# A change to a kernel

A Trainium2 kernel in raw Bass. Each change is traced through the code before it is run; then its result is given, and at the end why.

## The inputs

From the reference program:

~~~python
D_MODEL = 1024
BATCH = 1
SEQ = 1024
DEPTH = 1
DEC_BATCH = 1
DEC_SEQ = 64
PAST_LEN = 256
CHUNK = 64
Q_BLOCK = 128
N_HEADS = 8
HEAD_DIM = 64
ATTN_WIDTH = N_HEADS * HEAD_DIM
N_IDX_HEADS = 8
IDX_DIM = 64
TOPK_MAX = 256
GMLP_GROUPS = 4
GMLP_GROUP_DIM = 128
GMLP_WIDTH = GMLP_GROUPS * GMLP_GROUP_DIM
GMLP_CHUNK = 128
MIX_WIDTH = ATTN_WIDTH + GMLP_WIDTH
IN_SIZES = (ATTN_WIDTH, ATTN_WIDTH, ATTN_WIDTH, N_IDX_HEADS * IDX_DIM, IDX_DIM, N_IDX_HEADS, GMLP_WIDTH, GMLP_WIDTH)
IN_WIDTH = sum(IN_SIZES)
N_MEM = 256
MEM_HEADS = 4
MEM_HEAD_DIM = 128
MEM_WIDTH = MEM_HEADS * MEM_HEAD_DIM
D_FF = 4 * D_MODEL
EPS = 1e-6
LN_EPS = 1e-5
kernel_name = "hybrid_dsa_gmlp_stream_step"
_drawn_inputs = setup_inputs
def setup_inputs(seed: int = 0) -> dict:
    key = jax.random.key(seed)
    ks = jax.random.split(key, 32)
    f32 = jnp.float32
    nrm = lambda k, shape, scale: (jax.random.normal(k, shape, f32) * scale)
    gain = lambda k, shape: 1.0 + 0.01 * jax.random.normal(k, shape, f32)
    return {
        "x_prompt": nrm(ks[0], (BATCH, SEQ, D_MODEL), 1.0),
        "x_sample": nrm(ks[1], (DEC_BATCH, DEC_SEQ, D_MODEL), 1.0),
        "cache_attn_k": nrm(ks[2], (DEPTH, DEC_BATCH, PAST_LEN, N_HEADS, HEAD_DIM), 1.0),
        "cache_attn_v": nrm(ks[3], (DEPTH, DEC_BATCH, PAST_LEN, N_HEADS, HEAD_DIM), 1.0),
        "cache_idx_k": nrm(ks[4], (DEPTH, DEC_BATCH, PAST_LEN, IDX_DIM), 1.0),
        "cache_mem_k": nrm(ks[5], (DEPTH, DEC_BATCH, N_MEM, MEM_HEADS, MEM_HEAD_DIM), 1.0),
        "cache_mem_v": nrm(ks[6], (DEPTH, DEC_BATCH, N_MEM, MEM_HEADS, MEM_HEAD_DIM), 1.0),
        "mem_prompt": nrm(ks[7], (BATCH, N_MEM, D_MODEL), 1.0),
        "g_mix_pre": gain(ks[8], (DEPTH, D_MODEL)),
        "w_in": nrm(ks[9], (DEPTH, D_MODEL, IN_WIDTH), D_MODEL ** -0.5),
        "ln_gmlp_g": gain(ks[10], (DEPTH, GMLP_WIDTH)),
        "ln_gmlp_b": nrm(ks[11], (DEPTH, GMLP_WIDTH), 0.02),
        "w_s": nrm(ks[12], (DEPTH, GMLP_GROUPS, GMLP_CHUNK, GMLP_CHUNK), GMLP_CHUNK ** -0.5),
        "b_s": nrm(ks[13], (DEPTH, GMLP_GROUPS, GMLP_CHUNK), 0.1),
        "w_o": nrm(ks[14], (DEPTH, MIX_WIDTH, D_MODEL), MIX_WIDTH ** -0.5),
        "g_mix_post": gain(ks[15], (DEPTH, D_MODEL)),
        "g_mem_kv": gain(ks[16], (DEPTH, D_MODEL)),
        "w_mk": nrm(ks[17], (DEPTH, D_MODEL, MEM_WIDTH), D_MODEL ** -0.5),
        "w_mv": nrm(ks[18], (DEPTH, D_MODEL, MEM_WIDTH), D_MODEL ** -0.5),
        "g_mem_pre": gain(ks[19], (DEPTH, D_MODEL)),
        "w_mq": nrm(ks[20], (DEPTH, D_MODEL, MEM_WIDTH), D_MODEL ** -0.5),
        "w_mo": nrm(ks[21], (DEPTH, MEM_WIDTH, D_MODEL), MEM_WIDTH ** -0.5),
        "g_mem_post": gain(ks[22], (DEPTH, D_MODEL)),
        "g_ffn_pre": gain(ks[23], (DEPTH, D_MODEL)),
        "w1": nrm(ks[24], (DEPTH, D_MODEL, D_FF), D_MODEL ** -0.5),
        "w2": nrm(ks[25], (DEPTH, D_FF, D_MODEL), D_FF ** -0.5),
        "g_ffn_post": gain(ks[26], (DEPTH, D_MODEL)),
    }
def setup_inputs(seed=0):
    import zlib
    import numpy as np
    out = dict(_drawn_inputs(seed))
    spreads = {}
    factors = {'ln_gmlp_g': 5.442,
     'ln_gmlp_b': 2.755,
     'g_mix_post': 7.839,
     'g_mem_kv': 5.705,
     'g_mem_pre': 8.0,
     'g_mem_post': 8.0,
     'g_ffn_pre': 8.0,
     'g_ffn_post': 8.0}
    for name, (base, spread) in spreads.items():
        noise = np.random.default_rng([zlib.crc32(name.encode()), seed]).standard_normal(out[name].shape)
        drawn = base * np.exp(spread * noise) if base else spread * noise
        out[name] = jnp.asarray(drawn.astype(out[name].dtype))
    for name, factor in factors.items():
        out[name] = (out[name] * factor).astype(out[name].dtype)
    return out
~~~

## The kernel

This version passes the check below. Parts that the changes do not touch are left out, as marked.

~~~python
import concourse.bass as bass
from concourse import mybir
from contextlib import ExitStack
F32 = mybir.dt.float32
F32R = mybir.dt.float32r
BF16 = mybir.dt.bfloat16
I32 = mybir.dt.int32
ALU = mybir.AluOpType
ACT = mybir.ActivationFunctionType
AX = mybir.AxisListType
P = 128
D = 1024
KD = D // P
SEQ, DEC, PAST = 1024, 64, 256
T = SEQ + DEC
NP = SEQ // P
NT = NP + 1
# ... lines 18 to 22 left out
DFF = 4 * D
CHUNK = 64
# ... lines 25 to 34 left out
LIM = [P * (i + 1) for i in range(NP)] + [SKEYS]
MOFF = [sum(LIM[:i]) for i in range(NT)]
# ... lines 37 to 40 left out
W = 1024
AHEAD = 4
def rows_of(t):
    return DEC if t == NP else P
def tok(t):
    return slice(t * P, t * P + rows_of(t))
class Memory:
    def __init__(self, nc, at):
        self.nc, self.at = nc, at
    def put(self, name, shape, dtype=F32):
        size = mybir.dt.size(dtype)
        for n in shape[1:]:
            size *= n
        t = self.nc.alloc_sbuf_tensor_at(name, shape, dtype, offset=self.at)
        self.at = (self.at + size + 31) // 32 * 32
        return t
class Core:
    pass
class WeightStream:
    def __init__(self, c):
        self.loaded = [c.sem(f"w_loaded{i}") for i in range(2)]
        self.hi_done, self.lo_done, self.used = c.sem("w_hi_done"), c.sem("w_lo_done"), c.sem("w_used")
        self.first = 0
    def place(self, m, tag, slots=4):
# ... lines 65 to 70 stand in the diff
            sync.wait_ge(self.hi_done, g + off - 1)
            sync.wait_ge(self.lo_done, g + off - 1)
        dst = self.raw[:, g % 2, :]
        if len(src.shape) == 3:
            k, w = src.shape[1], src.shape[2]
            dst = self.raw[:, g % 2, 0:k * w].rearrange("p (k n) -> p k n", k=k)
        sync.dma_start(dst, src).then_inc(self.loaded[g % 2], 16)
    def split_hi(self, act, n, slot, used=None, off=0, width=W):
        g = self.first + n
        act.wait_ge(self.loaded[g % 2], off * 8 + 16 * (g // 2 + 1))
        if used is not None:
            act.wait_ge(self.used, self.first + used + off)
        act.activation(self.hi[:, slot, 0:width], self.raw[:, g % 2, 0:width], ACT.Copy).then_inc(self.hi_done, 1)
    def split_lo(self, pool, n, slot, off=0, width=W):
        g = self.first + n
        pool.wait_ge(self.hi_done, g + 1 + off)
        pool.tensor_tensor(self.lo[:, slot, 0:width], self.raw[:, g % 2, 0:width],
                           self.hi[:, slot, 0:width].bitcast(F32), ALU.subtract).then_inc(self.lo_done, 1)
    def split_both(self, pool, n, slot):
        g = self.first + n
        pool.wait_ge(self.loaded[g % 2], 16 * (g // 2 + 1))
        pool.tensor_copy(self.hi[:, slot, :], self.raw[:, g % 2, :]).then_inc(self.hi_done, 1)
        self.split_lo(pool, n, slot)
    def wait(self, pe, n, off=0):
        pe.wait_ge(self.hi_done, self.first + n + 1 + off)
        pe.wait_ge(self.lo_done, self.first + n + 1 + off)
    def wait_used(self, eng, n, off=0):
# ... lines 98 to 108 stand in the diff
    for k in range(len(xh)):
        for n, (x, w) in enumerate(((xh, wh), (xl, wh), (xh, wl))):
            last = pe.matmul(out, x[k], w[k], start=(k == 0 and n == 0), stop=(k == len(xh) - 1 and n == 2))
    return last
def by_features(w, o=0, n=4):
    return [w.rearrange("(k p) n -> p k n", p=P)[:, :, o + j * P:o + (j + 1) * P] for j in range(n)]
def by_rows(w, o=0):
    return [w.rearrange("(k p) n -> p k n", p=P)[:, 2 * q:2 * q + 2, o:o + 512] for q in range(4)]
def three_banks(ps, rows, bank, dst):
    yield ps[rows, bank:bank + 2, 0:384], dst[:, 0:768].rearrange("p (b n) -> p b n", b=2)
    yield ps[rows, bank + 2, 0:320], dst[:, 768:1088]
def halves(cols):
    return [cols] if cols <= 512 else [cols // 2] * 2
def norm_inputs(c, m):
    nc, ps = c.nc, c.ps
    XBUFS = 4
    xin = m.put("n_xin", [P, XBUFS, D])
    xn = m.put("n_xn", [P, 2, D])
    sq = m.put("n_sq", [P, D])
    g = m.put("n_g", [P, 2, D])
# ... lines 129 to 136 left out
    tr_done, hi_done, lo_done = sem("n_tr_done"), sem("n_hi_done"), sem("n_lo_done")
    ahead_at = [2, 4, 6, 8]
    assert len(ahead_at) == AHEAD
    def src(t):
        if t < NP:
            return c.x_prompt[0, tok(t), :]
# ... lines 143 to 145 left out
    def dst(hi, t):
        if t < NT:
            return (c.hth if hi else c.htl)[:, :, tok(t)]
        return (c.mth if hi else c.mtl)[:, :, (t - NT) * P:(t - NT + 1) * P]
    def pt(t):
        return ps[:, 2 * (t % 2):2 * (t % 2) + 2, :].rearrange("p b (k q) -> p (b k) q", q=P)
    with nc.Block() as block:
        @block.sync
        def _(sync):
            for t in range(N):
# ... lines 156 to 159 left out
                if t in ahead_at:
                    n = ahead_at.index(t)
                    c.w.load(sync, n, by_features(c.w_in[0], C_IQ)[n])
# ... lines 163 to 166 left out
        def _(pool):
# ... lines 168 to 172 left out
            for t in range(N):
                r = rows(t)
                pool.wait_ge(sq_done, t + 1)
                pool.tensor_scalar(ms[0:r, t:t + 1], ss[0:r, t:t + 1], 1.0 / D, EPS, ALU.mult, ALU.add).then_inc(ms_done, 1)
                pool.wait_ge(ms_done, t + 1)
                pool.tensor_tensor(rs[0:r, t:t + 1], ms[0:r, t:t + 1], c.neg_half[0:r, 0:1], ALU.pow).then_inc(rs_done, 1)
                if t - 2 in ahead_at:
                    c.w.split_lo(pool, ahead_at.index(t - 2), ahead_at.index(t - 2))
        @block.scalar
        def _(act):
# ... lines 183 to 190 left out
            for t in range(N):
# ... lines 192 to 194 left out
                act.activation(dst(True, t), pt(t)[:, :, 0:rows(t)], ACT.Copy).then_inc(hi_done, 1)
                if t in ahead_at:
                    c.w.split_hi(act, ahead_at.index(t), ahead_at.index(t))
        @block.vector
        def _(dve):
# ... lines 200 to 210 left out
            for t in range(N):
                if t + 1 < N:
                    scale(t + 1)
                dve.wait_ge(hi_done, t + 1)
                dve.tensor_tensor(dst(False, t), pt(t)[:, :, 0:rows(t)], dst(True, t).bitcast(F32),
                                  ALU.subtract).then_inc(lo_done, 1)
        @block.tensor
        def _(pe):
            pe.wait_ge(c.const_done, 3)
            for t in range(N):
                r = rows(t)
                pe.wait_ge(xn_done, t + 1)
                if t >= 2:
                    pe.wait_ge(lo_done, t - 1)
# ... lines 225 to 227 left out
def index_scores(c, m):
    nc, ps, sem = c.nc, c.ps, c.sem
# ... lines 230 to 241 left out
    tiles = by_features(c.w_in[0], C_IQ) + [c.w_in[0].rearrange("(k p) n -> p k n", p=P)[:, :, C_IK:C_IK + IKW]] + by_rows(c.w_mk[0]) + by_rows(c.w_mv[0])
    widths = [W] * 4 + [KD * IKW] + [W] * 8
# ... lines 244 to 246 left out
    with nc.Block() as block:
        @block.sync
        def _(sync):
            sync.dma_start(cik[:], c.cache_idx_k[0, 0].rearrange("(b p) e -> p b e", p=P)).then_inc(cache_in, 16)
            for n in range(AHEAD, NW):
                c.w.load(sync, n, tiles[n])
# ... lines 253 to 259 left out
            for n, tile in enumerate(by_features(c.w_in[0], C_Q)):
                c.w.load(sync, NW + n, tile)
# ... lines 262 to 265 left out
        def _(pool):
            for n in range(AHEAD, NW):
                c.w.split_lo(pool, n, n % 4, width=widths[n])
            c.w.wait_used(pool, NW)
            for n in range(AHEAD):
                c.w.split_both(pool, NW + n, n)
        @block.scalar
        def _(act):
            def split(n):
                c.w.split_hi(act, n, n % 4, n - 3 if n >= 4 else None, width=widths[n])
# ... lines 276 to 308 left out
            for u, (i, h) in enumerate(units):
# ... lines 310 to 320 left out
        def _(dve):
            for j in range(4):
                for hh in range(2):
                    r, o = slice(64 * hh, 64 * hh + 64), slice(64 - 64 * hh, 128 - 64 * hh)
                    hi = list(three_banks(ps, r, 3 * (j % 2), iq[r, 2 * j + hh, :]))
                    lo = list(three_banks(ps, r, 3 * (j % 2), iq[o, 2 * j + hh, :]))
                    for q in range(2):
                        dve.wait_ge(iq_hi, 4 * j + 2 * hh + q + 1)
                        dve.tensor_tensor(lo[q][1], hi[q][0], hi[q][1].bitcast(F32), ALU.subtract).then_inc(iq_lo, 1)
# ... lines 330 to 337 left out
            for u, (i, h) in enumerate(units):
# ... lines 339 to 350 left out
        def _(pe):
            for j in range(4):
# ... lines 353 to 355 left out
                gemm_features(c, pe, j, 3 * (j % 2)).then_inc(c.w.used, 1)
# ... lines 357 to 362 left out
            gemm_features(c, pe, 0, 0, IKW).then_inc(c.w.used, 1)
            def mkv_product(u):
# ... lines 365 to 370 left out
                slot = [(5 + 4 * out + k // 2) % 4 for k in range(KD)]
                cols = [slice(512 * (k % 2), 512 * (k % 2) + 512) for k in range(KD)]
                ms_ = slice(mt * P, (mt + 1) * P)
                last = gemm_tokens(pe, ps[:, 6 + u % 2, :], [c.mth[:, k, ms_] for k in range(KD)], [c.mtl[:, k, ms_] for k in range(KD)],
                            [c.w.hi[:, slot[k], cols[k]] for k in range(KD)], [c.w.lo[:, slot[k], cols[k]] for k in range(KD)])
                last.then_inc(mkv_mm if mt == 0 else c.w.used, 1 if mt == 0 else 4)
# ... lines 377 to 388 left out
            for u, (i, h) in enumerate(units):
# ... lines 390 to 393 left out
                for b, n in enumerate(halves(LIM[i])):
                    for q, keys in enumerate((ikh, ikl)):
                        last = pe.matmul(ps[0:r, 2 * (u % 3) + b, 0:n], iq[:, h, tok(i)], keys[:, k0 + b * n:k0 + b * n + n],
# ... lines 397 to 402 left out
def project_select(c, m, scratch):
    nc, ps, sem = c.nc, c.ps, c.sem
# ... lines 405 to 410 left out
    early = Memory(nc, scratch.at)
# ... lines 412 to 417 left out
    assert early.at <= scratch.at
# ... lines 419 to 428 left out
    tiles = [t for o in (C_Q, C_K, C_ZU) for t in by_features(c.w_in[0], o)] + [t for o in (C_V, C_ZV) for t in by_rows(c.w_in[0], o)]
# ... lines 430 to 435 left out
    def store_to(kind, t):
# ... lines 437 to 439 left out
        return (o[0][0, 0, tok(t)] if t < NP else o[1][0, 0]).rearrange("t h d -> t (h d)")
    with nc.Block() as block:
        @block.sync
        def _(sync):
            sync.dma_start(wsn, c.w_s[0].rearrange("g i j -> i g j")).then_inc(ws_in, 16)
            sync.dma_start(stage[:, 0:2, :], c.cache_attn_k[0, 0].rearrange("(b p) h d -> p b (h d)", p=P)).then_inc(cache_in, 16)
# ... lines 446 to 452 stand in the diff
                    store_range = range(0, NT)
                elif n == NW - 1:
                    store_range = range(NT, len(nat))
                else:
# ... lines 457 to 470 left out
        def _(pool):
            for n in range(AHEAD, NW):
                if n == AHEAD:
# ... lines 474 to 476 left out
                c.w.split_lo(pool, n, n % 4)
# ... lines 478 to 498 left out
        def _(act):
# ... lines 500 to 511 left out
            for j, i in enumerate(SEL):
# ... lines 513 to 519 left out
            for n in range(12):
                feature_tile(n)
                c.w.split_hi(act, n + 4, n % 4, n + 1)
            act.wait_ge(wtr_done, 1)
            act.activation(wst[:].rearrange("p g i -> p (g i)"), ps[:, WS_BANK, :], ACT.Copy).then_inc(wst_done, 1)
            for e, (kind, t) in enumerate(nat):
                if kind == "k":
                    for n in {0: (16, ), 1: (17, ), 2: (18, ), 3: (19, )}.get(t, ()):
                        c.w.split_hi(act, n, n % 4, 16)
# ... lines 529 to 546 left out
        def _(pe):
            evac = [0]
            for n in range(12):
# ... lines 550 to 559 left out
                gemm_features(c, pe, n % 4, 3 * (n % 2)).then_inc(c.w.used, 1)
# ... lines 561 to 574 left out
            for e, (kind, t) in enumerate(nat):
# ... lines 576 to 586 left out
                first = 12 if kind == "v" else 16
                if t == 0:
                    for q in range(4):
                        c.w.wait(pe, first + q)
                last = gemm_tokens(pe, ps[0:r, 6 + e % 2, :], [c.hth[:, k, tok(t)] for k in range(KD)], [c.htl[:, k, tok(t)] for k in range(KD)],
                                   [c.w.hi[:, k // 2, 512 * (k % 2):512 * (k % 2) + 512] for k in range(KD)],
                                   [c.w.lo[:, k // 2, 512 * (k % 2):512 * (k % 2) + 512] for k in range(KD)])
                if (kind, t) == ("v", NP):
                    last.then_inc(c.w.used, 4)
# ... lines 596 to 603 left out
            pe.sem_inc(c.w.used, 4)
        @block.vector
        def _(dve):
# ... lines 607 to 611 left out
            for i in reversed(range(NP)):
                late = c.mask[0:CHUNK, MOFF[i] + LIM[i] - CHUNK:MOFF[i] + LIM[i]]
                if i in SEL:
                    dve.memset(late, LEAST).then_inc(init_done, 1)
                else:
# ... lines 617 to 619 left out
                    dve.memset(late, MASKED).then_inc(init_done, 1)
# ... lines 621 to 652 left out
            for first, end in ((1, HIGH), (HIGH, 32)):
                with dve.Fori(first, end) as i:
# ... lines 655 to 658 left out
                if end == HIGH:
                    dve.sem_inc(high_used, 1)
# ... lines 661 to 680 left out
            for t in range(NT):
# ... lines 682 to 686 left out
                u = c.cat[:, NG:2 * NG, tok(t)]
                dve.tensor_tensor(u, s, u, ALU.mult).then_inc(gated, 1)
    c.w.end(NW)
class Loop:
    def __init__(self, sem, per, base=32):
        self.sem, self.per, self.base = sem, per, base
    def wait(self, eng, p, n):
        eng.wait_ge(self.sem, p * self.per + (self.base + n))
class Stacks:
    def __init__(self, c, m, gate):
        self.c, self.gate = c, gate
        self.kh = m.put("h_kh", [P, 2, KEYS], F32R)
        self.kl = m.put("h_kl", [P, 2, KEYS], F32R)
        self.qs = m.put("h_qs", [P, 2, T], F32R)
        self.hi, self.lo = (Loop(c.sem("h_stack_" + n), 6) for n in ("hi", "lo"))
# ... lines 702 to 706 left out
    def make_hi(self, p, hh, n, copy):
        k, q, r, o = self.parts(p, hh)
        if n < 2:
            copy(self.kh[64 * n:64 * n + 64, hh, :], k).then_inc(self.hi.sem, 1)
        else:
            copy(self.qs[r, hh, :], q).then_inc(self.hi.sem, 1)
    def make_lo(self, pool, p, hh, n):
        k, q, r, o = self.parts(p, hh)
        if n < 2:
            pool.tensor_tensor(self.kl[64 * n:64 * n + 64, hh, :], k, self.kh[r, hh, :].bitcast(F32), ALU.subtract).then_inc(self.lo.sem, 1)
        else:
            pool.tensor_tensor(self.qs[o, hh, :], q, self.qs[r, hh, :].bitcast(F32), ALU.subtract).then_inc(self.lo.sem, 1)
    def make_his(self, pool, p, hh):
        for n in range(3):
            self.hi.wait(pool, p, 3 * hh + n)
            pool.sem_inc(self.gate, 1)
            self.make_hi(p, hh, n, pool.tensor_copy)
    def make_los(self, pool, p, hh):
        for n in range(3):
            self.hi.wait(pool, p, 3 * hh + 3)
            self.lo.wait(pool, p, 3 * hh + n)
            pool.sem_inc(self.gate, 1)
            self.make_lo(pool, p, hh, n)
def attend_heads(c, m):
    nc, ps, sem = c.nc, c.ps, c.sem
    pts_out, gate = (sem("h_" + n) for n in ("pts_out", "gate"))
    stacks = Stacks(c, m, gate)
    kh, kl, qs, stack_hi, stack_lo = stacks.kh, stacks.kl, stacks.qs, stacks.hi, stacks.lo
# ... lines 735 to 755 left out
    with nc.Block() as block:
        @block.sync
        def _(sync):
            for s in loops:
                sync.sem_inc(s.sem, s.base)
            with sync.Fori(0, NG) as p:
# ... lines 762 to 767 left out
                sync.dma_start(c.w.raw[:, 1, :], c.w_o[0, bass.ds(p * P, P), :]).then_inc(wo_in.sem, 16)
        @block.scalar
        def _(act):
            def leave(p, u):
                hh, i = u // NT, u % NT
                pv_done.wait(act, p, OUTS * (hh - 1) + i // 2 + 1)
                for n, blocks in enumerate(groups[i]):
# ... lines 775 to 778 left out
                    if i < NP:
                        act.activation(pt[:, blocks[0]:blocks[0] + k, tok(i)], ps[:, b, 0:k * P].rearrange("p (k q) -> p k q", k=k), ACT.Copy).then_inc(tr_out.sem, 1)
# ... lines 781 to 792 left out
            with act.Fori(0, NG) as p:
                for u in range(U + 4):
                    if 1 <= u <= 3:
                        if u == 1:
                            qk_done.wait(act, p, 0)
                            act.sem_inc(gate, 1)
# ... lines 799 to 801 left out
                    for hh in range(2):
                        for x, tile in enumerate((3, 7, 8)):
# ... lines 804 to 813 left out
        def _(pool):
            def split(p):
                tile = bass.ds(p, 1)
                raw = c.w.raw[:, 1:2, :]
                wo_in.wait(pool, p, 16)
                stack_lo.wait(pool, p, 6)
                pool.sem_inc(gate, 1)
                pool.tensor_copy(c.w.hi[:, tile, :], raw).then_inc(wo_hi.sem, 1)
                wo_hi.wait(pool, p, 1)
                pool.sem_inc(gate, 1)
                pool.tensor_tensor(c.w.lo[:, tile, :], raw, c.w.hi[:, tile, :].bitcast(F32), ALU.subtract).then_inc(wo_lo.sem, 1)
# ... lines 825 to 834 left out
        def _(dve):
# ... lines 836 to 838 left out
            with dve.Fori(0, NG) as p:
                for u in range(U + 1):
                    if u < U:
# ... lines 842 to 847 left out
                        dve.sem_inc(gate, 1)
# ... lines 849 to 863 left out
        def _(pe):
            def transposes(p, u):
# ... lines 866 to 868 left out
                for n, blocks in enumerate(groups[i]):
                    q = turn(u) + n
                    tr_out.wait(pe, p, q - 1)
                    if i == NP:
                        pe.sem_inc(gate, 1)
                    for x, j in enumerate(blocks):
# ... lines 875 to 894 left out
            with pe.Fori(0, NG) as p:
                for u in range(U + 3):
                    if u < U:
# ... lines 898 to 906 left out
                        for b, n in enumerate(halves(LIM[i])):
                            for q, keys in enumerate((kh, kl)):
                                last = pe.matmul(ps[0:r, 2 * (u % 2) + b, 0:n], qs[:, hh, tok(i)], keys[:, hh, k0 + b * n:k0 + b * n + n],
                                                 start=(q == 0), stop=(q == 1))
                        last.then_inc(qk_done.sem, 1)
                    if u >= 3 and ((u - 3) % NT % 2 == 1 or (u - 3) % NT == NP):
                        output(p, u - 3)
# ... lines 914 to 923 stand in the diff
        self.ss, self.ms, self.rs = (m.put(tag + n, [P, 2 * NT + 2]) for n in ("_ss", "_ms", "_rs"))
        if g_pre is not None:
            self.xn = m.put(tag + "_xn", [P, D])
        self.x_in = [sem(tag + f"_x_in{i}") for i in range(2)]
        self.stored = [sem(tag + f"_stored{i}") for i in range(2)]
        self.g_in, self.sq_done, self.ms_done, self.rs_done = (sem(tag + n) for n in ("_g_in", "_sq_done", "_ms_done", "_rs_done"))
        self.normed, self.added, self.xn_done, self.tr_done, self.hi_done, self.lo_done = (
            sem(tag + n) for n in ("_normed", "_added", "_xn_done", "_tr_done", "_hi_done", "_lo_done"))
    def order(self, t, of_x):
        if self.g_pre is None:
# ... lines 934 to 937 left out
    def load_gains(self, sync):
        sync.dma_start(self.g[:, 0, :], self.g_post.partition_broadcast(P)).then_inc(self.g_in, 16)
        if self.g_pre is not None:
            sync.dma_start(self.g[:, 1, :], self.g_pre.partition_broadcast(P)).then_inc(self.g_in, 16)
    def load(self, sync, t):
        if t >= 2:
            sync.wait_ge(self.added, t - 1)
        sync.dma_start(self.x[0:rows_of(t), t % 2, :], self.x_src(t)).then_inc(self.x_in[t % 2], 16)
    def store(self, sync, t):
        sync.wait_ge(self.added, t + 1)
        sync.dma_start(self.x_dst(t), self.new[0:rows_of(t), t % 2, :]).then_inc(self.stored[t % 2], 16)
# ... lines 949 to 951 left out
    def square(self, act, t, of_x):
# ... lines 953 to 955 left out
        if of_x:
            act.wait_ge(self.added, t + 1)
        act.activation(self.junk[0:r, :].rearrange("p (b n) -> p b n", b=2), self.new[0:r, t % 2, :].rearrange("p (b n) -> p b n", b=2) if of_x else self.y(t),
                       ACT.Square, accum_out=self.ss[0:r, n:n + 1]).then_inc(self.sq_done, 1)
    def rstd(self, pool, t, of_x):
        r, n = rows_of(t), self.order(t, of_x)
        pool.wait_ge(self.sq_done, n + 1)
        pool.tensor_scalar(self.ms[0:r, n:n + 1], self.ss[0:r, n:n + 1], 1.0 / D, EPS, ALU.mult, ALU.add).then_inc(self.ms_done, 1)
        pool.wait_ge(self.ms_done, n + 1)
        pool.tensor_tensor(self.rs[0:r, n:n + 1], self.ms[0:r, n:n + 1], self.c.neg_half[0:r, 0:1], ALU.pow).then_inc(self.rs_done, 1)
    def add(self, dve, t):
        r, n = rows_of(t), self.order(t, False)
        if t == 0:
            dve.wait_ge(self.g_in, 16 if self.g_pre is None else 32)
        dve.wait_ge(self.rs_done, n + 1)
        if t >= 2:
            dve.wait_ge(self.stored[t % 2], 16 * (t // 2))
            if self.g_pre is not None:
                dve.wait_ge(self.xn_done, t - 1)
# ... lines 975 to 981 stand in the diff
        eng.wait_ge(self.normed, t + 1)
        eng.wait_ge(self.x_in[t % 2], 16 * (t // 2 + 1))
        eng.tensor_tensor(self.new[0:r, t % 2, :], self.new[0:r, t % 2, :], self.x[0:r, t % 2, :], ALU.add).then_inc(self.added, 1)
    def norm(self, dve, t):
# ... lines 986 to 991 left out
    def psum(self, t):
        b = self.trans_bank(t)
        return self.c.ps[:, b:b + 2, :].rearrange("p b (k q) -> p (b k) q", q=P)
    def transposes(self, pe, t):
        r = rows_of(t)
        pe.wait_ge(self.xn_done, t + 1)
        if t >= 1:
            pe.wait_ge(self.lo_done, t)
# ... lines 1000 to 1002 left out
    def hi(self, act, t):
        act.wait_ge(self.tr_done, t + 1)
        act.activation(self.c.hth[:, :, tok(t)], self.psum(t)[:, :, 0:rows_of(t)], ACT.Copy).then_inc(self.hi_done, 1)
    def lo(self, dve, t):
        dve.wait_ge(self.hi_done, t + 1)
        dve.tensor_tensor(self.c.htl[:, :, tok(t)], self.psum(t)[:, :, 0:rows_of(t)], self.c.hth[:, :, tok(t)].bitcast(F32),
                          ALU.subtract).then_inc(self.lo_done, 1)
    def act_step(self, act, t):
        if t < NT:
            self.square(act, t, False)
        if self.g_pre is not None:
            if 1 <= t <= NT:
                self.square(act, t - 1, True)
            if t >= 2:
                self.hi(act, t - 2)
# ... lines 1018 to 1024 stand in the diff
    def dve_step(self, dve, t):
        if t < NT:
            self.add(dve, t)
        if self.g_pre is not None:
            if 1 <= t <= NT:
# ... lines 1030 to 1036 stand in the diff
    c.w.hi = m.put("o_wh", [P, REST, W], F32R)
    c.w.lo = m.put("o_wl", [P, REST, W], F32R)
    wh = [ring_hi[:, k, :] for k in range(NG)] + [c.w.hi[:, k, :] for k in range(REST)]
    wl = [ring_lo[:, k, :] for k in range(NG)] + [c.w.lo[:, k, :] for k in range(REST)]
    e = Epilogue(c, m, "oe", lambda t: ps[0:rows_of(t), 2 * (t % 2):2 * (t % 2) + 2, :],
                 lambda t: c.x_prompt[0, tok(t), :] if t < NP else c.x_sample[0], lambda t: c.x1[tok(t), :],
                 c.g_mix_post, c.g_mem_pre, lambda t: 4 + 2 * (t % 2))
    cat_hi, cat_lo, y_done = (sem("o_" + n) for n in ("cat_hi", "cat_lo", "y_done"))
    wo = c.w_o[0].rearrange("(k p) n -> k p n", p=P)
    with nc.Block() as block:
        @block.sync
        def _(sync):
            for n in range(2):
                c.w.load(sync, n, wo[NG + n])
            e.load_gains(sync)
            e.load(sync, 0)
# ... lines 1053 to 1060 stand in the diff
                    e.load(sync, t + 2)
            e.all_stored(sync)
        @block.gpsimd
        def _(pool):
            for n in range(REST):
# ... lines 1066 to 1081 stand in the diff
                dve.wait_ge(cat_hi, t + 1)
                dve.tensor_tensor(c.htl[:, :, tok(t)], c.cat[:, :, tok(t)], c.hth[:, :, tok(t)].bitcast(F32), ALU.subtract).then_inc(cat_lo, 1)
            for t in range(NT + 2):
                e.dve_step(dve, t)
        @block.tensor
        def _(pe):
            for t in range(NT + 2):
                if t < NT:
                    r = rows_of(t)
                    pe.wait_ge(cat_lo, t + 1)
                    if t >= 2:
                        pe.wait_ge(e.normed, t - 1)
                    for k in range(KD):
                        if t == 0 and k >= NG:
                            c.w.wait(pe, k - NG)
                        for half in range(2):
                            n = slice(512 * half, 512 * half + 512)
                            for i, (x, w) in enumerate(((c.hth, wh), (c.htl, wh), (c.hth, wl))):
                                last = pe.matmul(ps[0:r, 2 * (t % 2) + half, :], x[:, k, tok(t)], w[k][:, n], start=(k == 0 and i == 0), stop=(k == KD - 1 and i == 2))
                    last.then_inc(y_done, 1)
# ... lines 1102 to 1110 stand in the diff
    km = m.put("m_k", [P, 2, MH, NMEM])
    vm = m.put("m_v", [P, 2, MB_, 512])
    pr = m.put("m_p", [P, 3, 2, NMEM])
# ... lines 1114 to 1120 stand in the diff
    scale = MHD ** -0.5
    wo = c.w_mo[0].rearrange("(k p) n -> k p n", p=P)
    tiles = by_features(c.w_mq[0]) + [wo[k] for k in range(4)]
    units = [(t, hp) for t in range(NT) for hp in range(2)]
    with nc.Block() as block:
        @block.sync
        def _(sync):
# ... lines 1128 to 1136 stand in the diff
            e.load(sync, 1)
            for t in range(NT):
                e.store(sync, t)
                if t + 2 < NT:
                    e.load(sync, t + 2)
# ... lines 1142 to 1164 stand in the diff
                    r = rows_of(t)
                    act.wait_ge(nm_done, u + 1)
                    if u >= 3:
                        act.wait_ge(tr_done, u - 2)
# ... lines 1169 to 1178 left out
                if u >= 3:
# ... lines 1180 to 1183 left out
                    act.activation(c.hth[:, 2 * hp:2 * hp + 2, tok(t)], ps[:, 4 + v % 2, 0:2 * P].rearrange("p (x q) -> p x q", q=P)[:, :, 0:r],
# ... lines 1185 to 1190 left out
        def _(dve):
            for u in range(len(units) + 3):
# ... lines 1193 to 1209 left out
                if u >= 3:
# ... lines 1211 to 1214 left out
                    dve.tensor_tensor(c.htl[:, 2 * hp:2 * hp + 2, tok(t)], ps[:, 4 + v % 2, 0:2 * P].rearrange("p (x q) -> p x q", q=P)[:, :, 0:r],
                                      c.hth[:, 2 * hp:2 * hp + 2, tok(t)].bitcast(F32), ALU.subtract).then_inc(o_lo, 1)
# ... lines 1217 to 1219 left out
        def _(pe):
            for j in range(4):
                if j in (1, 2):
                    s = j - 1
                    pe.wait_ge(kv_in, 64)
                    if s:
                        pe.wait_ge(k_done, s)
                    for h in range(MH):
# ... lines 1228 to 1237 stand in the diff
                if u < len(units):
                    t, hp = units[u]
                    r, s = rows_of(t), int(t == NP)
                    if u >= 2:
                        pe.wait_ge(exp_done, 2 * (u - 1))
                    for x in range(2):
                        last = pe.matmul(ps[0:r, u % 2, x * NMEM:(x + 1) * NMEM], qm[:, 2 * hp + x, tok(t)], km[:, s, 2 * hp + x, :], start=True, stop=True)
# ... lines 1245 to 1256 left out
                if u >= 3:
# ... lines 1258 to 1263 left out
                    for x in range(2):
                        h = 2 * hp + x
                        for b in range(MB_):
                            last = pe.matmul(ps[:, 4 + v % 2, x * P:x * P + r], vm[:, s, b, h * P:(h + 1) * P], pt[:, v % 2, 2 * x + b, 0:r],
# ... lines 1268 to 1274 stand in the diff
                    r = rows_of(t)
                    if t >= 2:
                        pe.wait_ge(e.normed, t - 1)
# ... lines 1278 to 1288 stand in the diff
    STEPS = DFF // (2 * P)
    LOOPS = (STEPS - 2) // 2
    fh = m.put("f_fh", [P, 2, 2, T], F32R)
    fl = m.put("f_fl", [P, 2, 2, T], F32R)
    y = m.put("f_y", [P, NT, D])
    late = Memory(nc, m.at)
    relu = m.put("f_relu", [P, T])
    sq = m.put("f_sq", [P, T])
    sq_end = m.at
    e = Epilogue(c, m, "fe", lambda t: y[0:rows_of(t), t, :].rearrange("p (b n) -> p b n", b=2),
                 lambda t: c.x2[tok(t), :], lambda t: c.o_y[0, tok(t), :] if t < NP else c.o_ys[0], c.g_ffn_post, None, None, late)
    assert late.at <= sq_end
# ... lines 1301 to 1306 left out
    def w1_tile(s, j, it=0):
        return w1[:, :, bass.ds(it * (4 * P) + (2 * s + j) * P, P)]
    def w2_tile(s, j, it=0):
        return w2[bass.ds(it * (4 * P) + (2 * s + j) * P, P), :]
    def a_tile(s, j):
        return j if s == 0 else 4 * s - 2 + j
    def b_tile(s, j):
        return 4 * s + 4 + j if s < STEPS - 1 else 4 * s + 2 + j
    def b_slot(s, j):
        return j if s == STEPS - 1 else 2 + j
    def every_step(eng, step):
# ... lines 1318 to 1320 left out
        step(STEPS - 1, 0)
    with nc.Block() as block:
        @block.sync
        def _(sync):
            sync.sem_inc(b_done, BASE)
# ... lines 1326 to 1332 stand in the diff
            e.load_gains(sync)
            e.load(sync, 0)
            e.load(sync, 1)
            load(0, 0)
            every_step(sync, load)
            for t in range(NT):
                e.store(sync, t)
                if t + 2 < NT:
                    e.load(sync, t + 2)
            e.all_stored(sync)
        @block.gpsimd
        def _(pool):
            def split(s, it):
                for j in range(2):
                    if s < STEPS - 1:
# ... lines 1348 to 1355 stand in the diff
            for t in range(NT + 1):
                e.pool_step(pool, t)
        @block.scalar
        def _(act):
            def step(s, it):
                for j in range(2):
# ... lines 1362 to 1366 left out
                    if s < STEPS - 1:
                        c.w.split_hi(act, a_tile(s + 1, j), j, off=it * 8)
                    act.wait_ge(sq_done, it * 4 + (2 * s + j + 1))
                    act.wait_ge(b_done, it * (2 * U) + (BASE + U * (s - 1)))
                    act.activation(fh[:, s % 2, j, :], sq[:, :], ACT.Copy).then_inc(f_hi, 1)
                if s < STEPS - 1:
# ... lines 1373 to 1380 stand in the diff
                act.wait_ge(y_added, BASE + U * (STEPS - 1) + 2 * t + 2)
                e.act_step(act, t)
        @block.vector
        def _(dve):
# ... lines 1385 to 1413 left out
            for t in range(NT + 1):
                if t < NT:
                    add(STEPS - 1, 2 * t, 0)
                    add(STEPS - 1, 2 * t + 1, 0)
                if t >= 1:
                    dve.wait_ge(y_added, BASE + U * (STEPS - 1) + 2 * t)
                    e.dve_step(dve, t - 1)
        @block.tensor
        def _(pe):
            def up(s, it):
                for j in range(2):
                    c.w.wait(pe, a_tile(s, j), off=it * 8)
                    if s:
                        pe.wait_ge(relu_done, it * 8 + (4 * s + 2 * j - 2))
                    gemm_features(c, pe, j, 3 * j).then_inc(a_done, 1)
            def down(s, it):
# ... lines 1430 to 1432 left out
                for u in range(U):
# ... lines 1434 to 1436 left out
                    last = gemm_tokens(pe, ps[0:rows_of(t), 6 + u % 2, :], [fh[:, s % 2, j, tok(t)] for j in range(2)], [fl[:, s % 2, j, tok(t)] for j in range(2)],
                                       [c.w.hi[:, b_slot(s, j), n] for j in range(2)], [c.w.lo[:, b_slot(s, j), n] for j in range(2)])
# ... lines 1439 to 1444 left out
            down(STEPS - 1, 0)
_INS = ["x_prompt", "x_sample", "cache_attn_k", "cache_attn_v", "cache_idx_k", "cache_mem_k", "cache_mem_v", "mem_prompt",
        "g_mix_pre", "w_in", "ln_gmlp_g", "ln_gmlp_b", "w_s", "b_s", "w_o", "g_mix_post", "g_mem_kv", "w_mk", "w_mv",
        "g_mem_pre", "w_mq", "w_mo", "g_mem_post", "g_ffn_pre", "w1", "w2", "g_ffn_post"]
_OUTS = [("o_y", (1, SEQ, D)), ("o_ys", (1, DEC, D)),
# ... lines 1450 to 1453 left out
def hybrid_stream_step(nc, ins, outs, phases=99, debug=None):
    with ExitStack() as stack:
# ... lines 1456 to 1458 left out
        (c.x_prompt, c.x_sample, c.cache_attn_k, c.cache_attn_v, c.cache_idx_k, c.cache_mem_k, c.cache_mem_v, c.mem_prompt,
         c.g_mix_pre, c.w_in, c.ln_gmlp_g, c.ln_gmlp_b, c.w_s, c.b_s, c.w_o, c.g_mix_post, c.g_mem_kv, c.w_mk, c.w_mv,
         c.g_mem_pre, c.w_mq, c.w_mo, c.g_mem_post, c.g_ffn_pre, c.w1, c.w2, c.g_ffn_post) = [
            ins[n][0] if n.startswith(("g_", "ln_")) else ins[n] for n in _INS]
        c.o_y, c.o_ys, c.o_kp, c.o_vp, c.o_ikp, c.o_mkp, c.o_mvp, c.o_ks, c.o_vs, c.o_iks, c.o_gv = [outs[n] for n, _ in _OUTS]
        c.ps = stack.enter_context(nc.psum_tensor("ps", [P, 8, 512], F32))
        c.x1 = nc.dram_tensor("x1", [T, D], F32, kind="Internal").ap()
        c.x2 = nc.dram_tensor("x2", [T, D], F32, kind="Internal").ap()
        m = Memory(nc, (nc.sbuf_base + 31) // 32 * 32)
# ... lines 1468 to 1470 left out
        cat_at = m.at
        c.cat = m.put("cat", [P, KD, T])
        mask_at = m.at
        c.mask = m.put("mask", [P, MCOLS])
        qk_at = m.at
        c.qt = m.put("qt", [P, NG, T])
        c.kt = m.put("kt", [P, NG, KEYS])
        small_at = m.at
        m.at = h_at = small_at + 8192
        c.hth = m.put("hth", [P, KD, T], F32R)
        c.htl = m.put("htl", [P, KD, T], F32R)
        ring_at = m.at
        c.w = WeightStream(c)
        c.w.place(m, "ring")
        assert m.at <= nc.sbuf_usable_end, m.at
        mem = Memory(nc, qk_at)
        c.mth = mem.put("mth", [P, KD, NMEM], F32R)
        c.mtl = mem.put("mtl", [P, KD, NMEM], F32R)
        norm_inputs(c, Memory(nc, cat_at))
        if phases >= 2:
            iq_mem = Memory(nc, cat_at)
            c.iq_at = iq_mem
            index_scores(c, mem)
            assert mem.at <= h_at
        if phases >= 3:
            project_select(c, Memory(nc, small_at), Memory(nc, cat_at))
        if phases >= 5:
            h = Memory(nc, small_at)
            attend_heads(c, h)
# ... lines 1500 to 1510 stand in the diff
            feed_forward(c, f)
            assert f.at <= h_at, (f.at, h_at)
        if debug:
            debug(nc, c)
# ... lines 1515 to 1529 left out
~~~

## The check

Each version is built for the chip and then run in the instruction-level simulator with its race detector on. The run must end, and the outputs must be finite and agree with the reference within bounds. A version can fail by a data race, a semaphore race, a deadlock, NaN or inf, wrong values, a read of memory that it has not written, or a refusal by the build. The simulator fills memory that was never written with NaN and refuses most reads of bytes that still belong to an earlier tile.

## Change 1, to the kernel above

~~~diff
--- before.py
+++ after.py
@@ -65,6 +65,11 @@
         self.raw = m.put(f"w_raw_{tag}", [P, 2, W])
         self.hi = m.put(f"w_hi_{tag}", [P, slots, W], F32R)
         self.lo = m.put(f"w_lo_{tag}", [P, slots, W], F32R)
+    def in_slots(self, hi, lo):
+        w = WeightStream.__new__(WeightStream)
+        w.loaded, w.hi_done, w.lo_done, w.used, w.first, w.raw = self.loaded, self.hi_done, self.lo_done, self.used, self.first, self.raw
+        w.hi, w.lo = hi, lo
+        return w
     def load(self, sync, n, src, off=0):
         g = self.first + n
         if g >= 2:
@@ -98,11 +103,12 @@
         eng.wait_ge(self.used, self.first + n + off)
     def end(self, n):
         self.first += n
-def gemm_features(c, pe, slot, bank, width=P):
+def gemm_features(c, pe, slot, bank, width=P, w=None):
+    w = w or c.w
     for k in range(KD):
-        for n, (w, x) in enumerate(((c.w.hi, c.hth), (c.w.hi, c.htl), (c.w.lo, c.hth))):
+        for n, (part, x) in enumerate(((w.hi, c.hth), (w.hi, c.htl), (w.lo, c.hth))):
             for b, (o, size) in enumerate(TB):
-                last = pe.matmul(c.ps[0:width, bank + b, 0:size], w[:, slot, k * width:(k + 1) * width],
+                last = pe.matmul(c.ps[0:width, bank + b, 0:size], part[:, slot, k * width:(k + 1) * width],
                                  x[:, k, o:o + size], start=(k == 0 and n == 0), stop=(k == KD - 1 and n == 2))
     return last
 def gemm_tokens(pe, out, xh, xl, wh, wl):
@@ -446,7 +452,7 @@
             sync.dma_start(bsb[:].rearrange("p g i -> p (g i)"), c.b_s[0].rearrange("g i -> (g i)").partition_broadcast(P)).then_inc(ln_in, 16)
             for n in range(AHEAD, NW):
                 c.w.load(sync, n, tiles[n])
-                if n == 15:
+                if n == 17:
                     sync.wait_ge(high_used, 1)
                     sync.dma_start(lng[:, 0, :], c.ln_gmlp_g.partition_broadcast(P)).then_inc(ln_in, 16)
                     sync.dma_start(lng[:, 1, :], c.ln_gmlp_b.partition_broadcast(P)).then_inc(ln_in, 16)
@@ -914,10 +920,10 @@
                     if 2 <= u < U + 2:
                         transposes(p, u - 2)
 class Epilogue:
-    def __init__(self, c, m, tag, y, x_src, x_dst, g_post, g_pre, trans_bank, late=None):
+    def __init__(self, c, m, tag, y, x_src, x_dst, g_post, g_pre, trans_bank, late=None, x_room=None):
         sem = c.sem
         self.c, self.y, self.x_src, self.x_dst, self.g_post, self.g_pre, self.trans_bank = c, y, x_src, x_dst, g_post, g_pre, trans_bank
-        self.x = m.put(tag + "_x", [P, 2, D])
+        self.x = (x_room or m).put(tag + "_x", [P, 2, D])
         self.new = (late or m).put(tag + "_new", [P, 2, D])
         self.g = m.put(tag + "_g", [P, 1 if g_pre is None else 2, D])
         self.junk = m.put(tag + "_junk", [P, D], BF16)
@@ -975,7 +981,9 @@
         new = self.new[0:r, t % 2, :].rearrange("p (b n) -> p b n", b=2)
         dve.scalar_tensor_tensor(out=new, in0=self.y(t), scalar=self.rs[0:r, n:n + 1], in1=self.g[0:r, 0, :].rearrange("p (b n) -> p b n", b=2),
                                  op0=ALU.mult, op1=ALU.mult).then_inc(self.normed, 1)
-        if self.g_pre is not None:
+        if self.g_pre is not None or t >= NT - 2:
+            if self.g_pre is None:
+                dve.wait_ge(self.added, t)
             self.residual(dve, t)
     def residual(self, eng, t):
         r = rows_of(t)
@@ -1018,7 +1026,7 @@
     def pool_step(self, pool, t):
         if t < NT:
             self.rstd(pool, t, False)
-        if self.g_pre is None and t >= 1:
+        if self.g_pre is None and 1 <= t < NT - 1:
             self.residual(pool, t - 1)
         if self.g_pre is not None and 1 <= t <= NT:
             self.rstd(pool, t - 1, True)
@@ -1030,7 +1038,7 @@
                 self.norm(dve, t - 1)
             if t >= 2:
                 self.lo(dve, t - 2)
-def mix_output(c, m):
+def mix_output(c, m, ahead):
     nc, ps, sem = c.nc, c.ps, c.sem
     ring_hi, ring_lo = c.w.hi, c.w.lo
     REST = KD - NG
@@ -1053,8 +1061,8 @@
             e.load(sync, 1)
             for n in range(2, REST):
                 c.w.load(sync, n, wo[NG + n])
-            for n in range(2):
-                c.w.load(sync, REST + n, by_features(c.w_mq[0])[n])
+            for n, tile in enumerate(by_features(c.w_mq[0])):
+                c.w.load(sync, REST + n, tile)
             for t in range(NT):
                 e.store(sync, t)
                 if t + 2 < NT:
@@ -1066,16 +1074,21 @@
                 c.w.split_lo(pool, n, n)
             for t in range(NT + 1):
                 e.pool_step(pool, t)
+                if t < AHEAD:
+                    ahead.split_lo(pool, REST + t, t)
         @block.scalar
         def _(act):
             for t in range(NT):
                 act.activation(c.hth[:, :, tok(t)], c.cat[:, :, tok(t)], ACT.Copy).then_inc(cat_hi, 1)
                 if 1 <= t <= REST:
                     c.w.split_hi(act, t - 1, t - 1)
+            act.wait_ge(cat_lo, NT)
             for t in range(NT + 2):
                 if t < NT:
                     act.wait_ge(y_done, t + 1)
                 e.act_step(act, t)
+                if t < AHEAD:
+                    ahead.split_hi(act, REST + t, t)
         @block.vector
         def _(dve):
             for t in range(NT):
@@ -1102,9 +1115,9 @@
                 if t >= 2:
                     e.transposes(pe, t - 2)
             pe.sem_inc(c.w.used, REST)
+    c.w.hi, c.w.lo = ring_hi, ring_lo
     c.w.end(REST)
-    c.w.hi, c.w.lo = ring_hi, ring_lo
-def memory_attend(c, m):
+def memory_attend(c, m, w, rooms):
     nc, ps, sem = c.nc, c.ps, c.sem
     qm = m.put("m_q", [P, MH, T])
     kn = m.put("m_kn", [P, 2, MB_, 512])
@@ -1114,7 +1127,7 @@
     pt = m.put("m_pt", [P, 2, 4, P])
     mx, nm, su, rc = (m.put("m_" + n, [P, 2, 2]) for n in ("mx", "nm", "su", "rc"))
     e = Epilogue(c, m, "me", lambda t: ps[0:rows_of(t), 2 * (t % 2):2 * (t % 2) + 2, :],
-                 lambda t: c.x1[tok(t), :], lambda t: c.x2[tok(t), :], c.g_mem_post, c.g_ffn_pre, lambda t: 4 + 2 * (t % 2))
+                 lambda t: c.x1[tok(t), :], lambda t: c.x2[tok(t), :], c.g_mem_post, c.g_ffn_pre, lambda t: 4 + 2 * (t % 2), *rooms)
     kv_in, ktr_done, k_done, q_done = (sem("m_" + n) for n in ("kv_in", "ktr_done", "k_done", "q_done"))
     lg_done, mx_done, nm_done, exp_done, rc_done, scaled, tr_done, pt_done, pv_done, o_hi, o_lo, y_done = (
         sem("m_" + n) for n in ("lg_done", "mx_done", "nm_done", "exp_done", "rc_done", "scaled", "tr_done", "pt_done", "pv_done", "o_hi", "o_lo", "y_done"))
@@ -1128,9 +1141,9 @@
             for s, (k, v) in enumerate(((c.o_mkp, c.o_mvp), (c.cache_mem_k, c.cache_mem_v))):
                 sync.dma_start(kn[:, s], k[0, 0].rearrange("(b p) h d -> p b (h d)", p=P)).then_inc(kv_in, 16)
                 sync.dma_start(vm[:, s], v[0, 0].rearrange("(b p) h d -> p b (h d)", p=P)).then_inc(kv_in, 16)
-            for n in range(2, 8):
+            for n in range(AHEAD, 8):
                 c.w.load(sync, n, tiles[n])
-            for n in range(2):
+            for n in range(AHEAD):
                 c.w.load(sync, 8 + n, by_features(c.w1[0])[n])
             e.load_gains(sync)
             e.load(sync, 0)
@@ -1142,23 +1155,23 @@
             e.all_stored(sync)
         @block.gpsimd
         def _(pool):
-            for n in range(8):
-                c.w.split_lo(pool, n, n % 4)
+            for n in range(AHEAD, 8):
+                w.split_lo(pool, n, n % 4)
+            for n in range(2):
+                c.w.split_both(pool, 8 + n, n)
             for t in range(NT + 1):
                 e.pool_step(pool, t)
         @block.scalar
         def _(act):
-            for n in range(4):
-                c.w.split_hi(act, n, n)
             for j in range(4):
                 if j in (1, 2):
                     s = j - 1
                     act.wait_ge(ktr_done, s + 1)
                     act.activation(km[:, s].rearrange("p (x h) m -> p x (h m)", x=2), ps[:, 6:8, :], ACT.Copy).then_inc(k_done, 1)
-                c.w.wait_used(act, j + 1)
+                w.wait_used(act, j + 1)
                 for src, dst in three_banks(ps, slice(0, P), 3 * (j % 2), qm[:, j, :]):
                     act.activation(dst, src, ACT.Copy).then_inc(q_done, 1)
-                c.w.split_hi(act, 4 + j, j, j + 1)
+                w.split_hi(act, 4 + j, j, j + 1)
             for u in range(len(units) + 3):
                 if u < len(units):
                     t, hp = units[u]
@@ -1228,10 +1241,10 @@
                         for b in range(MB_):
                             last = pe.transpose(ps[:, 6 + h // 2, (h % 2) * NMEM + b * P:(h % 2) * NMEM + (b + 1) * P], kn[:, s, b, h * P:(h + 1) * P], c.ident[:])
                     last.then_inc(ktr_done, 1)
-                c.w.wait(pe, j)
+                w.wait(pe, j)
                 if j >= 2:
                     pe.wait_ge(q_done, 2 * (j - 1))
-                gemm_features(c, pe, j, 3 * (j % 2)).then_inc(c.w.used, 1)
+                gemm_features(c, pe, j, 3 * (j % 2), w=w).then_inc(w.used, 1)
             pe.wait_ge(q_done, 8)
             pe.wait_ge(k_done, 2)
             for u in range(len(units) + 3):
@@ -1268,7 +1281,7 @@
                                              start=(b == 0), stop=(b == MB_ - 1))
                     last.then_inc(pv_done, 1)
             for n in range(4, 8):
-                c.w.wait(pe, n)
+                w.wait(pe, n)
             pe.wait_ge(o_lo, len(units))
             for t in range(NT + 2):
                 if t < NT:
@@ -1278,11 +1291,11 @@
                     for half in range(2):
                         n = slice(512 * half, 512 * half + 512)
                         last = gemm_tokens(pe, ps[0:r, 2 * (t % 2) + half, :], [c.hth[:, k, tok(t)] for k in range(4)], [c.htl[:, k, tok(t)] for k in range(4)],
-                                           [c.w.hi[:, k, n] for k in range(4)], [c.w.lo[:, k, n] for k in range(4)])
+                                           [w.hi[:, k, n] for k in range(4)], [w.lo[:, k, n] for k in range(4)])
                     last.then_inc(y_done, 1)
                 if t >= 2:
                     e.transposes(pe, t - 2)
-            pe.sem_inc(c.w.used, 4)
+            pe.sem_inc(w.used, 4)
     c.w.end(8)
 def feed_forward(c, m):
     nc, ps, sem = c.nc, c.ps, c.sem
@@ -1326,7 +1339,7 @@
             sync.sem_inc(y_added, BASE)
             def load(s, it):
                 for j in range(2):
-                    if s < STEPS - 1:
+                    if 0 < s < STEPS - 1:
                         c.w.load(sync, a_tile(s + 1, j), w1_tile(s + 1, j, it), off=it * 8)
                 for j in range(2):
                     c.w.load(sync, b_tile(s, j), w2_tile(s, j, it), off=it * 8)
@@ -1348,8 +1361,6 @@
                         c.w.split_lo(pool, a_tile(s + 1, j), j, off=it * 8)
                 for j in range(2):
                     c.w.split_lo(pool, b_tile(s, j), b_slot(s, j), off=it * 8)
-            for j in range(2):
-                c.w.split_lo(pool, a_tile(0, j), j)
             pool.memset(y[:].rearrange("p t n -> p (t n)"), 0.0).then_inc(y_zero, 1)
             split(0, 0)
             every_step(pool, split)
@@ -1373,8 +1384,6 @@
                     act.wait_ge(b_done, it * (2 * U) + (BASE + U * s))
                 for j in range(2):
                     c.w.split_hi(act, b_tile(s, j), b_slot(s, j), off=it * 8)
-            for j in range(2):
-                c.w.split_hi(act, a_tile(0, j), j)
             step(0, 0)
             every_step(act, step)
             for t in range(NT):
@@ -1500,11 +1509,15 @@
             assert h.at <= ring_at + 4 * W
         if phases >= 6:
             o = Memory(nc, mask_at)
-            mix_output(c, o)
+            slots = Memory(nc, cat_at)
+            cat_hi = slots.put("cat_w_hi", [P, AHEAD, W], F32R)
+            cat_lo = slots.put("cat_w_lo", [P, AHEAD, W], F32R)
+            mix_output(c, o, c.w.in_slots(cat_hi, cat_lo))
             assert o.at <= h_at, (o.at, h_at)
         if phases >= 7:
-            a = Memory(nc, cat_at)
-            memory_attend(c, a)
+            a = Memory(nc, slots.at)
+            rooms = [Memory(nc, ring_at + 4 * W * (2 + 4 * part + 2)) for part in range(2)]
+            memory_attend(c, a, c.w.in_slots(cat_hi, cat_lo), rooms)
             assert a.at <= h_at, (a.at, h_at)
         if phases >= 8:
             f = Memory(nc, cat_at)
~~~

### Trace

1. Hunks in order.
 - `in_slots`: a second `WeightStream` sharing `raw`, the semaphores and the current value of `first`, with other `hi`/`lo`.
 - `gemm_features`: gains `w=None`; the inner name becomes `part`.
 - `project_select`, sync: `if n == 15` becomes `if n == 17`; this moves the `lng` loads, the `high_used` wait and the first `store_range`.
 - `Epilogue`: `x_room` places `x`; `add` does the residual on VectorE for t >= NT-2 when `g_pre` is None; `pool_step` keeps t-1 = 0..6.
 - `mix_output`: loads all four `w_mq` tiles and splits them into `ahead`; new `act.wait_ge(cat_lo, NT)`; `c.w.hi, c.w.lo` are restored one line earlier.
 - `memory_attend`: takes `w` and `rooms`; loads 4..7, then four `w1` tiles 8..11; Pool splits 8 and 9 into the ring.
 - `feed_forward`: drops the load of tiles 2, 3 at s = 0 and the splits of tiles 0, 1.
 - Top level: `cat_w_hi`/`cat_w_lo` at `cat_at`; `a` starts at `slots.at`; two rooms lie in the ring.

2. Snapshot of `first`. It is copied by value, so is it stale anywhere? Let F be its value before `mix_output`. `ahead` is built there: `ahead.split_hi(act, REST + t, t)` has g = F+4+t, the same g that `c.w.load(sync, REST + n, tile)` uses. The second `in_slots` call runs after `mix_output` returned, past `c.w.end(REST)`, so it holds F+4, equal to `c.w.first` in `memory_attend`. `w or c.w` is safe, as no printed method gives the class a length. Closed.

3. Bytes of `cat_w_*`. Each is 4*1024*4 = 16384 B, 32768 together; `cat` is 8*1088*4 = 34816. They stay below `mask_at`, where `o` starts. Who still reads `cat` when ScalarE first writes `cat_w_hi`? Its readers in `mix_output` are ScalarE's own Copy and VectorE's subtract. `act.wait_ge(cat_lo, NT)` covers all nine subtracts, each of which waited on `cat_hi`, incremented by the Copy's completion. Pool writes `cat_w_lo` after `hi_done` reaches g+1. PE reads only `hth`, `htl`, `wh`, `wl`. Closed.

4. Deadlock in `mix_output`? Sync now issues loads 4..7 before `e.store(sync, 0)`.
 - Loads 4, 5 need hi/lo counts F+3 and F+4, given by tiles 0..3.
 - Load 6 needs F+5: tile 4, split after `act_step(0)` and `pool_step(0)`, which need only y_done 1 and sq_done.
 - Load 7 needs F+6: tile 5, split after `act_step(1)`, whose `square(0, True)` needs added 1. `add(0)` on VectorE needs rs_done, gains and x of tile 0, all issued earlier. `pool_step(1)` likewise needs no store.
 - The first `stored` wait is in `add(2)`. It needs store 0, which sync reaches after load 7. ScalarE at t = 2 needs added 2 (`add(1)`, with no stored wait), tr_done 1 and tile 6. At t = 3 it needs added 3, by then possible.
 No cycle. Splits 6 and 7 wait on their own loads, so none is in flight at the block's end. The next phase also finds all eight hi/lo counts present.

5. `memory_attend` counts, with B = F+4. Tiles 0..3 are already split, so `w.wait(pe, j)` passes at B+j+1. Load 4 needs B+3 and load 5 needs B+4, both met. ScalarE at j runs `w.split_hi(act, 4 + j, j, j + 1)` after `used` B+j+1, so PE has finished slot j; Pool's lo follows the hi. Load 8 needs tile 6 and load 9 tile 7. Load 10 needs tile 8 split on Pool, load 11 tile 9. Pool's sequence 4..7, 8, 9 depends on none of the gains or x loads that sync queues behind load 11, so sync gets through.

6. Does `hi_done` have two unordered incrementers? ScalarE adds for 4..7, Pool for 8 and 9. Pool's `split_lo(7)` waits hi_done >= B+8, all of ScalarE's increments, before `split_both` begins. ScalarE adds nothing more in that block. Inside `split_both` the subtract waits for its own copy, the semaphore wait the Trainium skill asks for in its GPSIMD page when one core may read another's output. No race.

7. Ring rooms. `raw` is 8192 B = units 0, 1 of 4096; `hi` is units 2..5; `lo` is units 6..9. Rooms start at 2+0+2 = 4 and 2+4+2 = 8. `*rooms` fills `late` then `x_room`, so `new` is units 4, 5 (hi slots 2, 3) and `x` is units 8, 9 (lo slots 2, 3). Pool writes slots 0 and 1 only, since `split_both(pool, 8 + n, n)` runs n = 0, 1. The old reader of all ring slots was `mix_output`'s PE, in the previous block. In `memory_attend` the products read `w.hi`/`w.lo` in the cat region, no longer the ring. Nothing overlaps.

8. Space for `a`. From `cat_at` to `h_at`: 34816 + mask + 17408 + 21504 + 8192. `MCOLS` is in a left-out line; with sum(LIM) = 4608+320 it is 19712 B, and KEYS is taken as 1344; the total is 101632. `a`: 32768 + m_q 17408 + m_kn 8192 + m_k 8192 + m_v 8192 + m_p 6144 + m_pt 4096 + four small 32 = 128, then g 8192, junk 2048, ss/ms/rs 3*96 = 288, xn 4096. Sum: 32768 + 52352 + 14624 = 99744. It fits by 1888 B, provided those two left-out constants are as inferred.

9. `feed_forward`. After `c.w.end(8)`, a_tile(0, j) = 0, 1 are old tiles 8, 9, in ring slots 0, 1 as `gemm_features(c, pe, j, 3 * j)` reads them. a_tile(1, j) = 2, 3 are old 10, 11: `by_features(c.w1[0])[2]` starts at column 256, and `w1_tile(1, 0)` at 2*128 = 256. They lie in `raw`, and ScalarE waits on `loaded` before its split. `load(0, 0)` with `0 < s` starts at b_tile(0, 0) = 4, needing count 3, met when `step(0, 0)` and `split(0, 0)` do tile 2. Removed splits and removed loads match one for one; totals of hi_done and lo_done are unchanged for later offsets. Slots 2, 3 are rewritten only after `all_stored` ended the previous phase.

10. Last residuals. NT = 9: Pool does t = 0..6 (`1 <= t < NT - 1`), VectorE 7 and 8; each tile exactly once. At t = 7 VectorE sets normed 8, waits added 7, then its residual waits normed 8, which orders the same-engine read after write. Pool's `pool_step(7)` does rstd(7) then residual(6), the latter needing only normed 7 and load(6), which follows added 5. At t = 8 VectorE waits added 8, its own; x of tile 8 is loaded after added 7. The `added` increments are thus ordered between the engines, and `store` sees tiles in order. All SBUF operands of the add start at partition 0. Closed.

11. `project_select`. Could the later stores stall something? Load 16 needs tile 14 and load 17 tile 15; tile 15 is split by ScalarE at n = 11 of the feature loop, before natural outputs begin. The first stores and `lng` loads follow, still behind `high_used`. Load 18 needs tile 16, split in the "k" part after `used` 16; it came after the same stores before too. The consumers of `ln_in` and the selection's inputs are left out; no printed line makes tiles 14 or 15 wait for a store.

12. Weighing. No printed wait is left unmet and no buffer has two unordered users. The riskiest new access is ScalarE's write of `cat_w_hi` over `cat`, closed by `act.wait_ge(cat_lo, NT)`. Residual doubt lies in the 1888 B margin, which rests on left-out constants, and in the unseen parts of `project_select`. The forecast is a pass.

Verdict before the run: it passes the check (chance of passing: 86 in 100).

### Result

The version passed the check.

## Why change 1 passed

A near version failed with a semaphore race:

~~~text
SemaphoreRace: DVE (I-8537) increments semaphore 243:fe_added from 7 to 8 and is not ordered after SP (I-7830)'s wait for it >= 7, which can be met by Pool (I-7947) (incremented it to 7) and also by this update: on hardware the wait may pass after either.
~~~

From that version to this one:

~~~diff
--- before.py
+++ after.py
@@ -983,4 +983,6 @@
                                  op0=ALU.mult, op1=ALU.mult).then_inc(self.normed, 1)
         if self.g_pre is not None or t >= NT - 2:
+            if self.g_pre is None:
+                dve.wait_ge(self.added, t)
             self.residual(dve, t)
     def residual(self, eng, t):
~~~

Moving the last two feed-forward residuals to VectorE gives `fe_added` two incrementers, Pool for tiles 0 to 6 and VectorE for tiles 7 and 8. The count is read as "every tile up to here is done": `store(6)` and `load(8)` both wait for `added` >= 7.

The line that keeps this right is `dve.wait_ge(self.added, t)`. At t = 7 VectorE adds tile 7 and increments only once Pool has taken the count to 7. At t = 8 it waits for 8, its own earlier increment.

The near version lacked exactly that wait. `add(7)` already needs `stored[1]` >= 48, so tile 5 has been stored and Pool has reached 6. Nothing put Pool's residual of tile 6 before VectorE's of tile 7. The message names this pair: SP's wait for >= 7 can be met by Pool's increment to 7 "and also by this update" on DVE. If VectorE came first, tile 6 could be stored before its residual, or tile 8 loaded into the `x` slot Pool still reads (not run). The deciding rule, that one wait must not be one that either of two different unordered increments can meet, comes from the message; the engines' roles come from the code.

On a chip. No chip run of this version is shown, and a pass in the simulator leaves that open.

The trace in hindsight. The forecast was right. Step 10 decided it: it quoted the order normed 8, added 7, residual, and concluded that `added` is ordered between the engines, which the near version's failure confirms. Step 12 nevertheless ranked the `cat_w_hi` write as riskiest.

Step 3's "PE reads only `hth`, `htl`, `wh`, `wl`" is false: `e.transposes(pe, t - 2)` waits for `xn_done`, and so also takes `oe_xn`, which is placed from `mask_at` upward, outside the new slots.

The sums in steps 7 and 8 recount correctly, 99744 of 101632 B. Step 8 guessed `MCOLS` and `KEYS`; step 11 rested on left-out consumers of `ln_in`. The pass settles that the space fits and that the moved loads do not deadlock in the simulator.

To carry over. When part of a loop's work moves to a second engine that increments the same counting semaphore, and a wait that does not need all increments of both engines takes the count as work finished in order, check at each change of engine that the next engine's first increment waits for the other engine's last one before it or comes after every wait that the other engine's increments so far are to meet.
